# A change to a kernel

A Trainium2 kernel in Tile. Each change is traced through the code before it is run; then its result is given, and at the end why.

## The inputs

From the reference program:

~~~python
D_MODEL = 1024
BATCH = 1
SEQ = 256
DEPTH = 2
N_HEADS_A = 8
HEAD_DIM_A = 64
KV_LATENT = 256
IDX_HEADS = 8
IDX_DIM = 64
TOPK_MAX = 256
Q_BLOCK = 128
SSM_D_INNER = 1024
SSM_HEADS = 16
SSM_HEAD_DIM = SSM_D_INNER // SSM_HEADS
SSM_GROUPS = 2
SSM_STATE = 128
SSM_CONV = 4
SSM_CHUNK = 128
SC_WIDTH = D_MODEL
SC_CONV = 3
D_FF = -(-8 * D_MODEL // (3 * 256)) * 256
EPS = 1e-6
A_SIZES = (N_HEADS_A * HEAD_DIM_A, KV_LATENT, IDX_HEADS * IDX_DIM, IDX_DIM, IDX_HEADS)
B_SIZES = (SSM_D_INNER, SSM_D_INNER + 2 * SSM_GROUPS * SSM_STATE, SSM_HEADS)
D_IN_EVEN = sum(A_SIZES) + sum(B_SIZES)
D_OUT_EVEN = N_HEADS_A * HEAD_DIM_A + SSM_D_INNER
DEPTH_2 = 1
HEAD_DIM = 64
FOX_HEADS = 8
SWA_HEADS = 8
SWA_KV_HEADS = 2
SWA_GROUP = SWA_HEADS // SWA_KV_HEADS
WINDOW = 128
ROPE_THETA = 10000.0
N_GROUPS = 8
EXPERTS_PER_GROUP = 8
N_EXPERTS = N_GROUPS * EXPERTS_PER_GROUP
TOP_K = 2
D_EXPERT = D_MODEL // 2
MOE_BLOCK = 128
FOX_W = FOX_HEADS * HEAD_DIM
N_IN = sum(IN_SPLITS)
def setup_inputs(seed=0):
    out = dict(first_inputs(seed))
    for name, value in second_inputs(seed + 1).items():
        if name != "x":
            out[name + "_2"] = value
    return out
def setup_inputs(seed=0):
    import zlib
    import numpy as np
    out = dict(_drawn_inputs(seed))
    spreads = {}
    factors = {'l0_kv_norm': 5.283,
     'l1_ffn_norm': 3.944,
     'b_gate_2': 8.0,
     'attn_sinks_2': 5.156,
     'b_group_2': 8.0,
     'b_expert_2': 7.894,
     'l0_conv_b': 2.671,
     'l0_ssm_norm': 3.369}
    for name, (base, spread) in spreads.items():
        noise = np.random.default_rng([zlib.crc32(name.encode()), seed]).standard_normal(out[name].shape)
        drawn = base * np.exp(spread * noise) if base else spread * noise
        out[name] = __import__('jax').numpy.asarray(drawn.astype(out[name].dtype))
    for name, factor in factors.items():
        out[name] = (out[name] * factor).astype(out[name].dtype)
    return out
~~~

## The kernel

This version passes the check below. Parts that the changes do not touch are left out, as marked.

~~~python
from contextlib import ExitStack
import itertools
import numpy as np
import concourse.bass as bass
import concourse.tile as tile
from concourse import mybir
F32 = mybir.dt.float32
F32R = mybir.dt.float32r
BF16 = mybir.dt.bfloat16
I32 = mybir.dt.int32
AF = mybir.ActivationFunctionType
ALU = mybir.AluOpType
AX = mybir.AxisListType
PSUM = bass.MemoryType.PSUM
P = 128
T = 256
D = 1024
KT = D // P
# ... lines 19 to 25 left out
NE = 64
# ... lines 27 to 30 left out
NLATE1 = 10
NSLOT = 11
HURRY = 40
NWARM = 20
# ... lines 35 to 44 stand in the diff
    ("tri", 128), ("ones", 128), ("invf", 32), ("part8", 3), ("head8", 8),
    ("g_ffn0", 8), ("g_c1", 8), ("c1w", 24), ("g_ffn1", 8), ("g_attn2", 8),
    ("g_final", 8), ("bgate", 16), ("bforget", 8), ("sinks", 8),
]
# ... lines 49 to 52 left out
def offsets(cols):
    at, o = {}, 0
    for n, w in cols:
# ... lines 56 to 64 left out
HALVES = (((0, 512), (512, 1024)),) * 2
QUARTERS = (0, 256), (512, 768), (256, 512), (768, 1024)
class Turn:
    units = HALVES
    def __init__(self, net, gain, head=None):
        self.net, self.gain = net, gain
        self.head = lambda: head and head(self)
        self.xh = net.xt.tile([P, KT, T], F32R, tag="xh", name="xh")
        self.xl = net.xt.tile([P, KT, T], F32R, tag="xl", name="xl")
        self.ss = net.sm.tile([P, 2], F32, tag="ss", name="ss")
    def part(self, b, cols):
        net, nc = self.net, self.net.nc
        k0, k1 = (c // P for c in cols)
        ps = net.flip(b, range(k0, k1))
        ks, dst, n = slice(k0, k1), slice(b * P, b * P + P), k1 - k0
        xg = net.xt.tile([P, 4, P], F32, tag="xg", name="xg", bufs=2)[:, :n]
        nc.vector.tensor_tensor(xg, ps, self.gain[:, ks, None].to_broadcast([P, n, P]), op=ALU.mult)
        nc.scalar.activation(self.xh[:, ks, dst], xg, AF.Copy)
        nc.vector.tensor_tensor(self.xl[:, ks, dst], xg, self.xh[:, ks, dst].bitcast(F32), op=ALU.subtract)
    def use(self, b, cols):
        pass
    def done(self, b):
        self.net.square(self.ss, b)
    def rstd(self):
        return self.net.rstd_of(self.net.sm, self.ss, 2, D, "rstd")
class FinalTurn(Turn):
    def __init__(self, net):
        super().__init__(net, net.gain2)
        self.ss2 = net.sm.tile([P, 2], F32, tag="ss", name="ss2")
# ... lines 94 to 96 left out
        self.net.nc.vector.tensor_tensor(x, x, self.net.fn, op=ALU.mult)
        self.net.square(self.ss2, b)
class Routing:
    units = HALVES[0], QUARTERS
    def head(self):
        pass
    def __init__(self, net):
        self.net, mp = net, net.moe
        self.wr = net.wr
# ... lines 106 to 122 stand in the diff
        net, nc = self.net, self.net.nc
        if not cols[0]:
            self.ps[b] = net.wk()
# ... lines 126 to 161 stand in the diff
        self.dbg = dbg or {}
        self.ringslot = None
    def dump(self, name, ap):
        if name in self.dbg:
            self.nc.sync.dma_start(self.dbg[name], ap)
    def c(self, name, a=0, b=None):
        cst, (o, w) = next((t, at[name]) for t, at in ((self.kept, KO), (self.cst, DO), (self.cst0, LO)) if name in at)
        return cst[:, o + a:o + (w if b is None else b)]
# ... lines 170 to 172 left out
    def chunk(self, src, n=1024):
# ... lines 174 to 180 left out
        hi = self.parts.tile([P, 1024], F32R, tag="whi", name="whi")
        lo = self.parts.tile([P, 1024], F32R, tag="wlo", name="wlo")
        nc.scalar.activation(hi[:, :n], raw[:, :n], AF.Copy)
        nc.vector.tensor_tensor(lo[:, :n], raw[:, :n], hi[:, :n].bitcast(F32), op=ALU.subtract)
        return hi, lo
    def mm3(self, ps, sh, sl, mh, ml, start, stop, **kw):
        mm = self.nc.tensor.matmul
        mm(ps, sh, mh, start=start, stop=False, **kw)
        mm(ps, sh, ml, start=False, stop=False, **kw)
        mm(ps, sl, mh, start=False, stop=stop, **kw)
    def acc(self):
        return self.psA.tile([P, 512], F32, tag="acc", name="acc")
    def wk(self):
        return self.psB.tile([P, 512], F32, tag="wk", name="wk")
    def btype(self, srcs, xh, xl, first=None, ps=None):
        ps = self.acc() if ps is None else ps
# ... lines 197 to 202 left out
    def rstd_of(self, pool, x, n, width, name):
        nc = self.nc
        r = pool.tile([P, n], F32, tag=name, name=name) if isinstance(name, str) else name
        nc.vector.tensor_scalar(r, x, 1.0 / width, EPS, op0=ALU.mult, op1=ALU.add)
        nc.gpsimd.tensor_tensor(r, r, self.mhalf[:, :n], op=ALU.pow)
        return r
    def row_of(self, cols, dst):
        n = len(cols)
        ps = self.wk()
        for i, col in enumerate(cols):
            self.nc.tensor.matmul(ps[:, i * P:(i + 1) * P], col.to_broadcast([P, P]), self.c("ident"),
                                  start=True, stop=True)
        self.nc.scalar.copy(dst, ps[:, :n * P])
    def out_chunk(self, src, accs, yh, yl, kt, first):
        hi, lo = self.chunk(src)
        for b in range(2):
            for half in range(2):
                sl = slice(half * 512, half * 512 + 512)
                self.mm3(accs[b][half], yh[:, kt, b * P:b * P + P], yl[:, kt, b * P:b * P + P],
                         hi[:, sl], lo[:, sl], first, False)
    def residual(self, accs, b, cols, scale=None):
        nc, (c0, c1) = self.nc, cols
# ... lines 225 to 229 left out
    def out_last(self, srcs, ys, accs, first, turn, scale=None, loaded=None):
        parts = [self.chunk(src) for src in srcs]
        if loaded:
            loaded()
        units = turn.units if turn else HALVES
        for b in range(2):
            for cols in units[b]:
                half, n, sl = cols[0] // 512, 0, slice(*cols)
                for (hi, lo), (yh, yl, kt) in zip(parts, ys):
                    self.mm3(accs[b][half][:, cols[0] - 512 * half:cols[1] - 512 * half],
                             yh[:, kt, b * P:b * P + P], yl[:, kt, b * P:b * P + P],
                             hi[:, sl], lo[:, sl], first and n == 0, n == len(ys) - 1,
                             skip_group_check=cols[0] % 512 > 0)
# ... lines 243 to 252 left out
        for cols in units[1]:
# ... lines 254 to 262 left out
        junk = self.xt.tile([P, D], BF16, tag="xg", name="junk", bufs=2)
        self.nc.scalar.activation(junk, self.x[:, b], AF.Square, accum_out=ss[:, b:b + 1])
    def flip(self, b, ks):
        ps = self.wk()
        for i, k in enumerate(ks):
            self.nc.tensor.transpose(ps[:, i * P:i * P + P], self.x[:, b, k * P:k * P + P], self.c("ident"))
        return ps[:, :P * len(ks)].rearrange("p (k t) -> p k t", t=P)
    def parts16(self, pool, ps, mask, n, name):
# ... lines 271 to 273 left out
        rest = pool.tile([3 * n, T], F32, name=name + "_r")
        nc.vector.tensor_copy(b[0], ps)
        nc.vector.tensor_tensor(rest, ps, b[0], op=ALU.subtract)
# ... lines 277 to 282 left out
    def rows(self, rstd):
        rb = self.sm.tile([P, T], F32, tag="rb", name="rb")
        self.row_of([rstd[:, 0:1], rstd[:, 1:2]], rb)
        return rb
# ... lines 287 to 289 left out
    def attend(self, pool, b, qT, kT, v, vcol, mask, oh, ol, bias=None, sinks=None):
# ... lines 291 to 307 left out
        def softmax(hs, rows, ps):
# ... lines 309 to 314 left out
            pt = pool.tile([P, 2, T], F32, tag="at_p", name="at_p", bufs=4)
# ... lines 316 to 326 left out
        def values(pairs):
            pTs = []
            for hs, rows, pt in pairs:
                tp = self.wk()
                for j in range(2):
                    for s in range(nb):
                        i = j * nb + s
                        nc.tensor.transpose(tp[:, i * P:i * P + P], pt[:, j, s * P:s * P + P], self.c("ident"))
                pT = pool.tile([P, 4, P], F32, tag="at_pT", name="at_pT", bufs=3)
                nc.scalar.copy(pT[:, :2 * nb].rearrange("p a t -> p (a t)"), tp[:, :2 * nb * P])
                pTs.append(pT)
            for j in range(2):
                for s in range(nb):
                    for (hs, rows, _), pT in zip(pairs, pTs):
                        h = hs[j]
                        nc.tensor.matmul(oT[rows, (h // 2) * P:(h // 2) * P + P], v[:, s, vcol(h):vcol(h) + 64],
                                         pT[:, j * nb + s], start=s == 0, stop=s == nb - 1)
        done = [scores(q4) for q4 in range(2)]
        oT = self.wk()
# ... lines 346 to 349 left out
        nc.scalar.activation(oh[:, :4, dst], o3, AF.Copy)
        nc.vector.tensor_tensor(ol[:, :4, dst], o3, oh[:, :4, dst].bitcast(F32), op=ALU.subtract)
    def begin(self, ctx, dense):
        tc = self.tc
        kp = ctx.enter_context(tc.tile_pool(name="kept", bufs=1))
        self.psB = ctx.enter_context(tc.tile_pool(name="psB", bufs=4, space=PSUM))
        self.kept = kp.tile([P, NKEPT], F32, name="kept")
        self.kept16 = kp.tile([P, NKEPT16], BF16, name="kept16")
        self.mhalf = kp.tile([P, 4], F32, name="mhalf")
# ... lines 359 to 365 stand in the diff
        self.m_swa = cp.tile([P, T], BF16, name="m_swa")
    def load_consts(self, op):
        nc, d = self.nc, self.d
        nc.sync.dma_start(self.cst, d["cst"])
# ... lines 370 to 372 left out
        nc.vector.tensor_scalar(self.negI, self.c("ident"), -BIG, None, op0=ALU.mult)
# ... lines 374 to 380 left out
    def layer0(self, turn):
        tc, nc, d = self.tc, self.nc, self.d
        with ExitStack() as ctx:
            op = ctx.enter_context(tc.tile_pool(name="l0", bufs=1))
            xh = self.xt.tile([P, KT, T], F32R, tag="xh", name="xh")
            xl = self.xt.tile([P, KT, T], F32R, tag="xl", name="xl")
# ... lines 387 to 391 left out
            nc.scalar.activation(warm, self.mhalf, AF.Copy)
            idle = op.tile([P, 256], BF16, name="idle")
            nc.vector.memset(idle, 0.0)
            self.busy(idle, NWARM, idle[:, :P])
            g0 = []
            for q in range(4):
                if q % 2 == 0:
                    xr = self.ring.tile([P, 1024], F32, tag="raw", name="xr")
                sl = slice(q % 2 * 512, q % 2 * 512 + 512)
# ... lines 401 to 412 left out
            ss = self.sm.tile([P, 2], F32, tag="ss", name="ss")
            self.square(ss, 0)
            junk = self.xt.tile([P, D], BF16, tag="xg", name="junk", bufs=2)
            nc.vector.scalar_tensor_tensor(junk, self.x[:, 1], 1.0, self.x[:, 1], op0=ALU.mult, op1=ALU.mult,
                                           accum_out=ss[:, 1:2])
            rstd = self.rstd_of(self.sm, ss, 2, D, "rstd")
# ... lines 419 to 432 left out
            with tc.tile_pool(name="dsa", bufs=1) as dp:
# ... lines 434 to 456 left out
                    junk = self.xt.tile([P, D], BF16, tag="xg", name="junk", bufs=2)
                    nc.scalar.activation(junk[:, :256], ckv[:, b], AF.Square, accum_out=ssk[:, b:b + 1])
                nc.vector.tensor_tensor(ikT, accs[2][:, :T], rb, op=ALU.mult)
                rk = self.rstd_of(self.sm, ssk, 2, 256, "rk")
# ... lines 461 to 551 left out
        ps = self.wk()
# ... lines 553 to 559 left out
        ps = self.wk()
# ... lines 561 to 611 left out
    def mamba(self, ctx, xs, zs, cb, dt, decays, yah, yal, turn):
        tc, nc, d, cv = self.tc, self.nc, self.d, self.cv
        mp = ctx.enter_context(tc.tile_pool(name="mam", bufs=1))
# ... lines 615 to 621 left out
                    nc.tensor.transpose(ps[:, i * P:i * P + P], xs[:, g * 4 + i, b * P:b * P + P], self.c("ident"))
# ... lines 623 to 628 left out
        ss = mp.tile([P, 4], F32, name="ssg")
# ... lines 630 to 661 left out
        def project(c0, uh, ul, k0, scale, turn=None):
# ... lines 663 to 678 left out
        nc.scalar.activation(e, t, AF.Exp, scale=-1.0)
# ... lines 680 to 701 left out
    def ffn(self, turn, w, nxt):
        tc, nc, d = self.tc, self.nc, self.d
        with tc.tile_pool(name="ffn", bufs=2) as fp:
            rstd = turn.rstd()
# ... lines 706 to 751 left out
            last = step(new)
# ... lines 753 to 756 left out
    def layer1(self, turn, nxt):
        tc, nc, d = self.tc, self.nc, self.d
        with tc.tile_pool(name="l1", bufs=2) as lp:
# ... lines 760 to 795 left out
    def angles(self, pool):
# ... lines 797 to 801 left out
        cs = self.cpool.tile([P, 2, 2, 32], F32, name="cs")
# ... lines 803 to 817 left out
        self.cs = cs
# ... lines 819 to 828 left out
    def mixer(self, turn):
        tc, nc, d = self.tc, self.nc, self.d
        gates_pool = tc.tile_pool(name="b2", bufs=1)
        with gates_pool as gp:
# ... lines 833 to 835 left out
            with tc.tile_pool(name="att2", bufs=1) as ap:
                xh, xl = turn.xh, turn.xl
                r1, ss = turn.rstd(), turn.ss2
# ... lines 839 to 888 left out
                        nc.tensor.transpose(tp[:, i * P:i * P + P], ro[:, i * P:i * P + P], self.c("ident"))
# ... lines 890 to 931 left out
            for i in range(2):
                for s in range(2):
                    if i == 0 and s == 1:
                        self.slot(NMID - 1, mid[NMID - 1])
                    for j in range(2):
# ... lines 937 to 939 left out
                        for m in range(2):
                            c0 = m * P
# ... lines 942 to 946 left out
                for j in range(2):
                    sl = slice(4 * i + 2 * j, 4 * i + 2 * j + 2)
                    g = gates[0][:, sl]
                    nc.vector.tensor_tensor(g, g, gates[1][:, sl], op=ALU.add)
                    nc.scalar.activation(mh[:, sl], g, AF.Copy)
                    nc.vector.tensor_tensor(ml[:, sl], g, mh[:, sl].bitcast(F32), op=ALU.subtract)
# ... lines 953 to 957 left out
        last = range(8 - NLAST, 8)
        self.out_last([d["b2_out"][c] for c in last], [(mh, ml, c) for c in last], accs, False, turn,
# ... lines 960 to 962 left out
    def slot(self, i, t=None):
# ... lines 964 to 967 left out
        parts = 4 if i == 3 * NE - 1 else 1
        n = 4096 // parts
        for c in range(parts):
            self.nc.sync.dma_start(t[:, c * n:c * n + n], self.d["wx"][e, w, :, c * n:c * n + n])
        self.pieces[i] = t
    def open_moe(self):
        self.moe = self.outer.enter_context(self.tc.tile_pool(name="moe", bufs=1, side="right", reuse_waits="tile"))
        self.wr = self.moe.tile([P, KT, 72], F32, name="wr")
        self.nc.sync.dma_start(self.wr, self.d["w_rout"])
# ... lines 977 to 989 stand in the diff
        for i in ids:
            self.slots[i] = pool
            tiles[i] = pool.tile([P, 4096], F32, tag=f"w{i}", name=f"w{i}")
# ... lines 993 to 1000 left out
    def route(self, rp, lg):
# ... lines 1002 to 1004 left out
        nc.vector.tensor_reduce(gm[:, :, 0], lg[:, :, :8], axis=AX.X, op=ALU.max)
        grp = self.take(rp, lg[:, :, :8], gm, "grp")
        t4 = rp.tile([P, 2, 8, 8], F32, name="t4")
        sel = rp.tile([P, 2, 8], F32, name="rsel")
        for b in range(2):
            nc.vector.scalar_tensor_tensor(t4[:, b], grp[:, b, :, None].to_broadcast([P, 8, 8]), TAKEN,
                                           lg[:, b, 8:].rearrange("p (g j) -> p g j", g=8),
                                           op0=ALU.is_equal, op1=ALU.mult)
        nc.vector.tensor_reduce(sel, t4.rearrange("p b g j -> p b j g"), axis=AX.X, op=ALU.add)
        top = rp.tile([P, 2, 8], F32, name="top")
        v12 = rp.tile([P, 2, 8], F32, name="v12")
        for b in range(2):
            nc.vector.max(top[:, b], sel[:, b])
        self.busy(self.x[:, 0, :256], 2, top.rearrange("p b j -> p (b j)"))
# ... lines 1019 to 1029 left out
        rk = rp.tile([P, 2, NE], F32, name="rk")
        ps = self.wk()
# ... lines 1032 to 1036 left out
        self.rk = rk
        self.dump("rk", rk)
        self.chosen = lg, gm, grp, sel, top, ex, og4, eb
    def gates(self, rp):
        nc = self.nc
        lg, gm, grp, sel, top, ex, og4, eb = self.chosen
# ... lines 1043 to 1053 left out
        rev = self.c("rev")
        for b in range(2):
            nc.vector.scalar_tensor_tensor(o1[:, b], sel[:, b], top[:, b, 0:1], rev, op0=ALU.is_equal, op1=ALU.mult)
        nc.vector.tensor_reduce(ix, o1, axis=AX.X, op=ALU.max)
# ... lines 1058 to 1073 left out
        gt = rp.tile([P, 2, NE], F32, name="gt")
# ... lines 1075 to 1078 left out
        self.gt = gt
        self.dump("gt", gt)
        ps = self.wk()
        for b in range(2):
            nc.tensor.matmul(ps[:NE, 0:1], eb[:, b], self.c16("ones", 0, 1), start=b == 0, stop=b == 1)
        thr = rp.tile([NE, 7], F32, name="thr")
        more = rp.tile([NE, 1], F32, name="more")
        more16 = rp.tile([NE, 1], BF16, name="more16")
        nc.vector.tensor_scalar(thr, self.c("iota4", 0, 7)[:NE], 32.0, None, op0=ALU.mult)
        nc.vector.tensor_scalar(thr, thr, ps[:NE, 0:1], 0.0, op0=ALU.is_lt, op1=ALU.add, accum_out=more)
        nc.vector.tensor_copy(more16, more)
        ps = self.wk()
        mb = more16.to_broadcast([NE, P])
        nc.tensor.matmul(ps[:, :NE], mb, self.c16("stri")[:NE, :NE], start=True, stop=True)
        nc.tensor.matmul(ps[:, NE:2 * NE], mb, self.c16("tri")[:NE, :NE], start=True, stop=True)
        self.ends = rp.tile([P, NE], F32, name="ends")
        nc.vector.tensor_copy(self.ends, ps[:, NE:2 * NE])
        key = rp.tile([P, 2, NE], F32, name="key")
        kv = rp.tile([P, 2, NE], F32, name="kv")
        nc.vector.scalar_tensor_tensor(key, ps[:, None, :NE].to_broadcast([P, 2, NE]), 32.0, self.rk,
                                       op0=ALU.mult, op1=ALU.add)
        nc.vector.tensor_scalar(kv, self.rk, 33.0, None, op0=ALU.is_ge)
        nc.vector.scalar_tensor_tensor(key, key, -32.0, kv, op0=ALU.add, op1=ALU.mult)
        for i in range(2):
            nc.vector.tensor_tensor(kv, key, es[i], op=ALU.mult)
            nc.vector.tensor_reduce(self.keys[:, i], kv, axis=AX.X, op=ALU.add)
        self.nmore = rp.tile([1, 1], I32, name="nmore")
        nc.vector.tensor_copy(self.nmore, self.ends[0:1, NE - 1:NE])
    def gather(self, dest, sel, n):
        nc = self.nc
        per = 512 // n
        for j0 in range(0, 8, per):
# ... lines 1111 to 1145 stand in the diff
        p5 = pt[:, :256].rearrange("p (f g n) -> p f g n", f=2, g=2)
        sl = pool.tile([P, 2, 64], F32, tag="sl", name="sl", bufs=2)
        nc.scalar.activation(sl, p5[:, :, 0], AF.Silu)
# ... lines 1149 to 1191 stand in the diff
                    nc.tensor.matmul(ps[32 * c:32 * c + 32, :256], xe[:, j, e % 4 * 32:e % 4 * 32 + 32],
                                     w13[j // 4][:, o:o + 256], start=j == 0, stop=j == 7,
                                     tile_position=(0, 32 * c))
        for e in range(NE):
            last = e == NE - 1
            if e % 4 == 0:
                xe = self.moe.tile([P, 8, P], F32, tag="xe", name="xe", bufs=2)
                if e:
                    gather(e, 4, xe)
                else:
                    gather(0, 1, xe[:, :, :32])
            if e not in h1:
                up(e)
            if e == 0:
# ... lines 1206 to 1216 stand in the diff
                self.busy(h.rearrange("p f n -> p (f n)"), 8)
            if last:
                self.finish(mp, h, w2, dg, fn)
                break
            ps = self.wk()
# ... lines 1222 to 1231 stand in the diff
            if e == NE // 2 - 1:
                self.further(mp)
            if e == NE - 3:
                s = (3 * NE - NSLOT) % NSLOT
                fn = self.slots[s].tile([P, 4096], F32, tag=f"w{s}", name="fn2")[:, :D]
                for half in range(2):
                    g = self.c("g_fin2", 4 * half, 4 * half + 4)
                    self.row_of([g[:, k:k + 1] for k in range(4)], fn[:, half * 512:half * 512 + 512])
    def busy(self, rhs, n, lhs=None):
        lhs = self.c("ident") if lhs is None else lhs
        ps = self.wk()[:lhs.shape[-1], :rhs.shape[-1]]
        for _ in range(n):
            self.nc.tensor.matmul(ps, lhs, rhs, start=True, stop=True)
    def down(self, ps, h, w2, k, c):
        o = c * 1024 + k * 256
        self.nc.tensor.matmul(ps[32 * c:32 * c + 32, :256], h[:, k % 2, (k // 2) * 32:(k // 2) * 32 + 32],
                              w2[:, o:o + 256], start=k == 0, stop=k == 3, tile_position=(0, 32 * c))
    def further(self, mp):
# ... lines 1250 to 1254 left out
        with tc.If(n > 0), tc.For_i(0, n, 1):
            ne = mp.tile([1, NE], F32, name="ne")
# ... lines 1257 to 1259 left out
            nc.vector.tensor_copy(ei, ef)
            r = nc.sync.value_load(ei[0:1, 0:1], min_val=0, max_val=NE - 1)
            io = mp.tile([P, P], F32, name="io")
            c32 = mp.tile([P, 1], F32, name="c32")
# ... lines 1264 to 1282 stand in the diff
                    w = mp.tile([P, 512], F32, tag="mw", name="mw")
                    src = d["wx"][bass.ds(r, 1), j // 4].rearrange("e p n -> p (e n)")
                    o = i * 2048 + j % 4 * 512
                    nc.sync.dma_start(w, src[:, o:o + 512])
# ... lines 1287 to 1293 stand in the diff
                for i in range(2):
                    w = mp.tile([P, 512], F32, tag="mw", name="mw")
                    nc.sync.dma_start(w.rearrange("p (c n) -> p c n", c=2), src[:, 2 * i:2 * i + 2, k])
                    for c in (2 * i, 2 * i + 1):
                        nc.tensor.matmul(ps[32 * c:32 * c + 32, :256],
# ... lines 1299 to 1305 stand in the diff
        nc = self.nc
        fn = fn.rearrange("p (c n) -> p c n", c=4)
# ... lines 1308 to 1314 stand in the diff
            ps = self.wk()
            for k in range(4):
                for c in range(c0, c1):
                    self.down(ps, h, w2, k, c)
            nc.vector.tensor_copy(y[32 * c0:32 * c1], ps[32 * c0:32 * c1, :256])
        def add(c0, c1):
            self.combine(y, dT, range(c0, c1), True)
            for c in range(c0, c1):
                for b in range(2):
                    junk = mp.tile([P, 256], BF16, tag="junkf", name="junkf", bufs=2)
                    nc.scalar.activation(junk, res[c][b], AF.Square, accum_out=ss[:, b, c:c + 1])
                if c < 3:
                    for b in range(2):
                        nc.vector.tensor_tensor(os[b][:, c], res[c][b], fn[:, c], op=ALU.mult)
# ... lines 1329 to 1332 left out
        nc.vector.tensor_reduce(s2, ss, axis=AX.X, op=ALU.add)
        r = self.rstd_of(mp, s2, 2, D, "rf")
        def scale(b, c0, c1):
            o = os[b][:, c0:c1]
            if b:
                nc.scalar.activation(o, o, AF.Copy, scale=r[:, 1:2])
            else:
                nc.vector.tensor_scalar(o, o, r[:, 0:1], None, op0=ALU.mult)
        for c0 in (0, 2):
            for b in range(2):
                if c0:
                    scale(b, 2, 3)
# ... lines 1345 to 1348 left out
                nc.sync.dma_start(self.out[b * P:b * P + P, 256 * c0:256 * c0 + 512], os[b][:, c0:c0 + 2].rearrange("p c n -> p (c n)"))
def build(tc, d, out, dbg=None):
    net = Net(tc, d, out, dbg)
    with ExitStack() as ctx:
        net.outer = ctx
        with ExitStack() as dense:
            net.begin(ctx, dense)
            net.xt = dense.enter_context(tc.tile_pool(name="xt", bufs=1))
            with ExitStack() as bufs2:
                net.xt = bufs2.enter_context(tc.tile_pool(name="xt", bufs=1))
                with ExitStack() as accs:
                    net.psA = accs.enter_context(tc.tile_pool(name="psA", bufs=4, space=PSUM))
                    with ExitStack() as bufs:
                        net.ring = bufs.enter_context(tc.tile_pool(name="ring", bufs=6))
                        net.parts = bufs.enter_context(tc.tile_pool(name="parts", bufs=6))
# ... lines 1364 to 1371 left out
                    net.parts = bufs2.enter_context(tc.tile_pool(name="parts2", bufs=3, reuse_waits="tile"))
                    net.open_slots("early", range(NEARLY))
                    net.ringslot = net.open_slots("ringslot", [NRING], False)[NRING]
                    net.turns = itertools.cycle(range(4))
                    rt = net.mixer(turn)
                psR = ctx.enter_context(tc.tile_pool(name="psR", bufs=1, space=PSUM))
                net.res = [psR.tile([P, 512], F32, name=f"res{c}") for c in range(4)]
# ... lines 1379 to 1389 stand in the diff
                                        net.x[:, :, 256 * c:256 * c + 256], start=True, stop=False,
                                        skip_group_check=True)
        net.open_slots("late", range(NLATE1, NSLOT))
        net.moe2 = ctx.enter_context(tc.tile_pool(name="moe2", bufs=1, side="right", reuse_waits="tile"))
        net.experts()
def b_tiles(w):
    n = w.shape[1] // P
    return np.ascontiguousarray(w.reshape(KT, P, n, P).transpose(2, 1, 0, 3).reshape(n, P, 1024))
def a_tiles(w, m=512):
    n = w.shape[1] // m
    return np.ascontiguousarray(w.reshape(4, 2, P, n, m).transpose(3, 0, 2, 1, 4).reshape(4 * n, P, 2 * m))
def o_tiles(w):
    return np.ascontiguousarray(w.reshape(-1, P, 1024))
def kcols(g):
    return g.reshape(-1, P).T
def rep(v):
    return np.broadcast_to(v.reshape(1, -1), (P, v.size))
def layouts(i):
    f = np.float32
    d = {}
    d["x"] = np.ascontiguousarray(i["x"].reshape(2, P, D).transpose(1, 0, 2))
    d["xT"] = np.ascontiguousarray(i["x"].reshape(T, KT, P).transpose(2, 1, 0).reshape(P, KT * T))
# ... lines 1412 to 1415 left out
    cst = {
        "ident": np.eye(P, dtype=f), "tri": (k <= l).astype(f), "stri": (k < l).astype(f),
# ... lines 1418 to 1421 left out
        "rev": rep(np.arange(8, 0, -1, dtype=f)), "iota4": rep(np.tile(np.arange(1, 33, dtype=f), 4)),
        "g_fin2": kcols(i["final_norm_2"]), "invf": rep(f(10000.0) ** (-half * f(2.0) / f(64))),
        "kvn": kcols(i["l0_kv_norm"]),
        "convw": i["l0_conv_w"].reshape(4, 12, P).transpose(2, 1, 0).reshape(P, 48),
        "convb": kcols(i["l0_conv_b"]), "ssmn": kcols(i["l0_ssm_norm"]),
        "dch": kcols(np.repeat(i["l0_D"], 64)),
        "g_ffn0": kcols(i["l0_ffn_norm"]), "g_c1": kcols(i["l1_conv_norm"]),
# ... lines 1429 to 1435 stand in the diff
        "sinks": rep(i["attn_sinks_2"][0]),
        "brout": np.concatenate([rep(i["b_group_2"][0]), rep(i["b_expert_2"][0])], 1),
    }
    for name, cols in (("kept", KEPT_COLS), ("cst", DENSE_COLS), ("cst0", L0_COLS)):
        d[name] = np.ascontiguousarray(np.concatenate([cst[n].reshape(P, w) for n, w in cols], 1), dtype=f)
    d["g_attn0"] = np.ascontiguousarray(kcols(i["l0_attn_norm"]))
# ... lines 1442 to 1446 left out
    d["w_ukv"] = np.ascontiguousarray(np.stack(
        [i["l0_w_uk"].transpose(2, 0, 1).reshape(2, P, 512), i["l0_w_uv"].transpose(1, 0, 2).reshape(2, P, 512)]
    ).transpose(2, 0, 1, 3).reshape(P, 2048))
    d["l0_out"] = o_tiles(i["l0_out_w"])
    for n in ("l0", "l1"):
        gu = np.concatenate([i[n + "_w_gate"].reshape(D, NSTEP, 256), i[n + "_w_up"].reshape(D, NSTEP, 256)], 2)
        d[n + "_gu"], d[n + "_gu_b"] = a_tiles(gu[:, 0]), b_tiles(gu[:, 1:].reshape(D, -1))
# ... lines 1454 to 1457 left out
    d["pos"] = np.ascontiguousarray(i["positions_2"].reshape(2, P).T)
# ... lines 1459 to 1464 left out
    d["b2_proj"] = np.concatenate(
        [np.ascontiguousarray(i[n][0].reshape(4, P, 4, 256).transpose(2, 1, 0, 3).reshape(4, P, 1024))
         for n in ("w_proj_fox_2", "w_proj_swa_2")], 0)
    d["b2_out"] = o_tiles(i["w_out_2"][0])
    wr = np.concatenate([i["w_group_2"][0], i["w_expert_2"][0]], 1)
    d["w_rout"] = np.ascontiguousarray(wr.reshape(KT, P, 72).transpose(1, 0, 2))
# ... lines 1471 to 1477 stand in the diff
def kernel(**inputs):
    import concourse.bacc as bacc
    from concourse.bass_utils import run_bass_kernel_spmd
    arrays = layouts({n: np.asarray(a) for n, a in inputs.items()})
# ... lines 1482 to 1484 left out
    out = nc.dram_tensor("out_y", (T, D), F32, kind="ExternalOutput").ap()
# ... lines 1486 to 1488 left out
    return r.results[0]["out_y"].reshape(1, T, D)
~~~

## The check

Each version is built for the chip and then run in the instruction-level simulator with its race detector on. The run must end, and the outputs must be finite and agree with the reference within bounds. A version can fail by a data race, a semaphore race, a deadlock, NaN or inf, wrong values, a read of memory that it has not written, or a refusal by the build. The simulator fills memory that was never written with NaN and refuses most reads of bytes that still belong to an earlier tile. Tile gives a tile its slot at its first write; tiles of one tag take their slots in the order in which the code first writes them, while other ready work may be reordered; a deadlock over slots is found when the kernel is built. The race detector takes semaphore waits and drains, with what follows from them, as order. Queue order serves between TensorE's matmuls and transposes, except in the row-tile case below; on another engine it does not order a compute instruction's write after an earlier compute instruction's read, whatever the distance. It also counts as data races, when nothing orders them, two engines on one PSUM bank and 32-partition quadrant, reads included; two matmuls from different row tiles of one tiling mode into one bank and quadrant; and two Pool instructions in which different Q7 cores both read or both write the same 16 partitions, the cores being counted from each operand's start partition. A wait on an engine's compute instruction covers its earlier compute instructions. Most reads of SBUF or PSUM bytes last written under another tensor's name are refused, padding included.

## Change 1, to the kernel above

~~~diff
--- before.py
+++ after.py
@@ -35,10 +35,11 @@
 ORDER = "c4 c5 b0 b1 c6 a0 c7 c8 a1 c9 d0 d1 z0 z1 z2 z3"
 DBANK = "wk"
 NLAST = 3
+WIDE = range(4, NE - 2)
 MAGIC = 1.5 * 2.0 ** 23
 TWO_PI = (6.28125, 0.0019350051879882812, 2 * np.pi - 6.28125 - 0.0019350051879882812)
 KEPT_COLS = [
-    ("ident", 128), ("iota4", 128), ("rev", 8), ("g_ffn2", 8), ("g_moe", 8), ("g_fin2", 8), ("brout", 72),
+    ("ident", 128), ("iota4", 128), ("rev", 8), ("g_ffn2", 8), ("g_fin2", 8), ("brout", 72),
 ]
 KEPT16 = [("tri", 128), ("stri", 128), ("ones", 128)]
 DENSE_COLS = [
@@ -106,17 +107,17 @@
         net.nc.vector.tensor_tensor(self.wr, self.wr, net.c("g_ffn2")[:, :, None].to_broadcast([P, KT, 72]),
                                     op=ALU.mult)
         net.keys = mp.tile([P, 2, 2], F32, name="keys")
-        self.rstd = mp.tile([P, 2], F32, name="rstd3")
+        net.rstd3 = mp.tile([P, 2], F32, name="rstd3")
         self.ss = mp.tile([P, 2], F32, name="ss3")
         self.lg = mp.tile([P, 2, 72], F32, name="lg")
         self.xT = [mp.tile([P, KT, P], F32, tag="xe", name="xT3", bufs=2) for _ in range(2)]
-        self.ps, self.rest = {}, {}
+        self.ps = {}
     def part(self, b, cols):
         net, nc = self.net, self.net.nc
         k0, k1 = (c // P for c in cols)
         ps = net.flip(b, range(k0, k1))
         if b:
-            self.flipped = nc.vector.tensor_copy(self.xT[b][:, k0:k1], ps)
+            nc.vector.tensor_copy(self.xT[b][:, k0:k1], ps)
         else:
             nc.scalar.copy(self.xT[b][:, k0:k1], ps)
     def use(self, b, cols):
@@ -126,36 +127,12 @@
         for k in range(cols[0] // P, cols[1] // P):
             self.last = nc.tensor.matmul(self.ps[b][:, :72], self.xT[b][:, k], self.wr[:, k],
                                          start=k == 0, stop=k == KT - 1)
-        if not b:
-            self.rows(0, cols)
-            self.rows2(0, cols)
     def done(self, b):
         net, nc = self.net, self.net.nc
         net.square(self.ss, b)
-        rstd = net.rstd_of(net.moe, self.ss[:, b:b + 1], 1, D, self.rstd[:, b:b + 1])
-        if b:
-            with net.tc.issue_after(self.flipped.ins):
-                for cols in self.units[1]:
-                    self.rows(1, cols)
+        rstd = net.rstd_of(net.moe, self.ss[:, b:b + 1], 1, D, net.rstd3[:, b:b + 1])
         nc.vector.scalar_tensor_tensor(self.lg[:, b], self.ps[b][:, :72], rstd, net.c("brout"),
                                        op0=ALU.mult, op1=ALU.add)
-    def rows(self, b, cols):
-        net, nc = self.net, self.net.nc
-        c0, c1 = cols
-        x = net.x[:, b, c0:c1].rearrange("p (q j) -> p j q", j=8)
-        if b:
-            rest = self.xT[0][:, c0 // P:c1 // P].rearrange("p k t -> p (k t)")
-        else:
-            rest = net.xt.tile([P, 512], F32, tag="xg", name="rest", bufs=2)
-        rest = self.rest[b, cols] = rest.rearrange("p (j q) -> p j q", j=8)
-        g = net.xg[b][0][:, :, c0 // 8:c1 // 8]
-        nc.scalar.activation(g, x, AF.Copy)
-        nc.vector.tensor_tensor(rest, x, g, op=ALU.subtract)
-    def rows2(self, b, cols):
-        nc, rest = self.net.nc, self.rest[b, cols]
-        g = [t[:, :, cols[0] // 8:cols[1] // 8] for t in self.net.xg[b]]
-        nc.scalar.activation(g[1], rest, AF.Copy)
-        nc.vector.tensor_tensor(g[2], rest, g[1], op=ALU.subtract)
 class Net:
     def __init__(self, tc, d, out, dbg=None):
         self.tc, self.nc, self.d, self.out = tc, tc.nc, d, out
@@ -359,7 +336,7 @@
         cp = dense.enter_context(tc.tile_pool(name="const", bufs=1))
         self.cpool = cp
         self.sm = dense.enter_context(tc.tile_pool(name="small", bufs=2))
-        self.x = cp.tile([P, 2, D], F32, name="x")
+        self.x = kp.tile([P, 2, D], F32, name="x")
         self.cst = cp.tile([P, NDENSE], F32, name="cst")
         self.negI = cp.tile([P, P], BF16, name="negI")
         self.m_causal = cp.tile([P, T], BF16, name="m_causal")
@@ -977,13 +954,6 @@
     def late_slots(self):
         self.open_slots("mid2", range(NMID, NRING))
         self.slot(NRING, self.ringslot)
-        self.rows0 = self.outer.enter_context(
-            self.tc.tile_pool(name="rows0", bufs=1, side="right", reuse_waits="tile"))
-        self.xg = {}
-        self.row_tiles(self.rows0, 0, range(3))
-        self.row_tiles(self.rows0, 1, range(1))
-    def row_tiles(self, pool, b, parts):
-        self.xg.setdefault(b, []).extend(pool.tile([P, 8, P], BF16, name=f"xg{b}{i}") for i in parts)
     def open_slots(self, name, ids, now=True):
         pool = self.outer.enter_context(self.tc.tile_pool(name=name, bufs=1, side="right", reuse_waits="tile"))
         tiles = {}
@@ -1111,35 +1081,15 @@
             ps = self.wk()
             for j in range(j0, min(8, j0 + per)):
                 for b in range(2):
-                    for i in range(3):
-                        nc.tensor.matmul(ps[:, (j - j0) * n:(j - j0) * n + n], self.xg[b][i][:, j], sel[:, b],
-                                         start=b + i == 0, stop=b + i == 3)
+                    nc.tensor.matmul(ps[:, (j - j0) * n:(j - j0) * n + n], self.x[:, b, j * P:j * P + P], sel[:, b],
+                                     start=b == 0, stop=b == 1)
             m = min(8, j0 + per) - j0
             nc.vector.tensor_tensor(dest[:, j0:j0 + m], ps[:, :m * n].rearrange("p (j n) -> p j n", j=m),
-                                    self.c("g_moe", j0, j0 + m)[:, :, None].to_broadcast([P, m, n]), op=ALU.mult)
-    def split_rstd(self, pool, rstd):
+                                    self.c("g_ffn2", j0, j0 + m)[:, :, None].to_broadcast([P, m, n]), op=ALU.mult)
+    def activate(self, pool, ps):
         nc = self.nc
-        self.rs3 = pool.tile([P, 2, 3], BF16, name="rs3")
-        rest = pool.tile([P, 2], F32, name="rs_rest")
-        nc.vector.tensor_copy(self.rs3[:, :, 0], rstd)
-        nc.vector.tensor_tensor(rest, rstd, self.rs3[:, :, 0], op=ALU.subtract)
-        nc.vector.tensor_copy(self.rs3[:, :, 1], rest)
-        nc.vector.tensor_tensor(self.rs3[:, :, 2], rest, self.rs3[:, :, 1], op=ALU.subtract)
-    def factors(self, sel, n):
-        nc = self.nc
-        ps = self.wk()
-        for e in range(n):
-            for b in range(2):
-                for c in range(4):
-                    nc.tensor.matmul(ps[32 * c:32 * c + 32, 3 * e:3 * e + 3], sel[:, b, 32 * e:32 * e + 32],
-                                     self.rs3[:, b], start=b == 0, stop=b == 1, tile_position=(0, 32 * c))
-        rs = self.moe2.tile([P, 4], F32, tag="rs", name="rs", bufs=3)[:, :n]
-        nc.vector.tensor_reduce(rs, ps[:, :3 * n].rearrange("p (e i) -> p e i", i=3), axis=AX.X, op=ALU.add)
-        return rs
-    def activate(self, pool, ps, rs):
-        nc = self.nc
-        a = pool.tile([P, 256], F32, tag="a", name="a", bufs=2)
-        nc.scalar.activation(a, ps[:, :256], AF.Copy, scale=rs)
+        a = pool.tile([P, 512], F32, tag="a", name="a", bufs=1)[:, :256]
+        nc.scalar.copy(a, ps[:, :256])
         pt = self.wk()
         for hf in range(2):
             nc.tensor.transpose(pt[:, hf * P:hf * P + P], a[:, hf * P:hf * P + P], self.c("ident"))
@@ -1149,43 +1099,65 @@
         h = pool.tile([P, 2, 64], F32, tag="h", name="h", bufs=2)
         nc.vector.tensor_tensor(h, p5[:, :, 1], sl, op=ALU.mult)
         return h
+    def activate2(self, pool, ps):
+        nc = self.nc
+        a = pool.tile([P, 512], F32, tag="a", name="a", bufs=1)[:64]
+        nc.scalar.copy(a, ps[:64])
+        pt = self.wk()
+        for k in range(4):
+            nc.tensor.transpose(pt[:, k * 64:k * 64 + 64], a[:, k * P:k * P + P], self.c("ident")[:64, :64])
+        p4 = pt[:, :256].rearrange("p (c f g n) -> p g f c n", c=2, f=2, g=2)
+        sl = pool.tile([P, 2, 64], F32, tag="sl", name="sl", bufs=2)
+        h = pool.tile([P, 2, 64], F32, tag="h", name="h", bufs=2)
+        s4, h4 = (t.rearrange("p f (c n) -> p f c n", c=2) for t in (sl, h))
+        nc.scalar.activation(s4, p4[:, 0], AF.Silu)
+        nc.vector.tensor_tensor(h4, p4[:, 1], s4, op=ALU.mult)
+        return h
     def spread(self, pool, dg):
         nc = self.nc
         ps = self.wk()
         for b in range(2):
             nc.tensor.transpose(ps[:, b * P:b * P + P], dg[:, b], self.c("ident"))
-        dT = pool.tile([P, T], F32, tag="dT", name="dT", bufs=2)
+        dT = pool.tile([P, T], F32, tag="dT", name="dT", bufs=1)
         nc.scalar.copy(dT, ps[:, :T])
         return dT
-    def combine(self, y, dT, cs=range(4), last=False, busy=0):
+    def combine(self, y, dT, cs=range(4), last=False):
         nc = self.nc
         for b in range(2):
             for c in cs:
                 r = slice(32 * c, 32 * c + 32)
                 nc.tensor.matmul(self.res[c][:, b * 256:b * 256 + 256], dT[r, b * P:b * P + P], y[r], start=False,
                                  stop=last and b == 1, tile_position=(32 * c, 0), skip_group_check=True)
-                if busy and c % 2:
-                    self.busy(y, busy)
-    def sel(self, e, n):
-        sel = self.moe2.tile([P, 2, P], BF16, tag="sel", name="sel", bufs=2)[:, :, :32 * n]
-        i32 = self.c("iota4", 0, 32)
-        for b in range(2):
-            self.nc.vector.tensor_tensor(sel[:, b].rearrange("p (e s) -> p e s", e=n),
-                                         i32[:, None, :].to_broadcast([P, n, 32]),
-                                         self.rk[:, b, e:e + n, None].to_broadcast([P, n, 32]), op=ALU.is_equal)
-        return sel
+    def combine4(self, y4, dT):
+        for c in range(4):
+            for b in range(2):
+                self.nc.tensor.matmul(self.res[c][:, b * 256:b * 256 + 256], dT[:, b * P:b * P + P],
+                                      y4[:, c * 256:c * 256 + 256], start=False, stop=False, skip_group_check=True)
+    def picks(self, dest, e, n, factor):
+        for b in range(2):
+            for i in range(n):
+                self.nc.vector.tensor_scalar(dest[:, b, 32 * i:32 * i + 32], self.c("iota4", 0, 32),
+                                             self.rk[:, b, e + i:e + i + 1], factor(b, e + i),
+                                             op0=ALU.is_equal, op1=ALU.mult)
     def experts(self):
         tc, nc, d = self.tc, self.nc, self.d
         mp = self.moe2
-        rs, h1 = {}, {}
+        h1 = {}
         def gather(e, n, xe):
-            sel = self.sel(e, n)
+            sel = mp.tile([P, 2, P], F32, tag="sel", name="sel", bufs=1)[:, :, :32 * n]
+            self.picks(sel, e, n, lambda b, e: self.rstd3[:, b:b + 1])
             self.gather(xe, sel, 32 * n)
-            f = self.factors(sel, n)
-            rs.update({e + i: f[:, i:i + 1] for i in range(n)})
         def up(e):
             h1[e] = ps = self.wk()
             w13 = [self.pieces.pop(3 * e + w) for w in range(2)]
+            if e in WIDE:
+                for j in range(8):
+                    for c in range(2):
+                        o = c * 2048 + (j % 4) * 512
+                        nc.tensor.matmul(ps[32 * c:32 * c + 32], xe[:, j, e % 4 * 32:e % 4 * 32 + 32],
+                                         w13[j // 4][:, o:o + 512], start=j == 0, stop=j == 7,
+                                         tile_position=(0, 32 * c))
+                return
             for j in range(8):
                 for c in range(4):
                     o = (c // 2) * 2048 + (j % 4) * 512 + (c % 2) * 256
@@ -1206,11 +1178,19 @@
                 gather(1, 3, xe[:, :, 32:])
                 self.gates(self.rt)
             w2 = self.pieces.pop(3 * e + 2)
-            dg = mp.tile([P, 2, P], F32, tag="dg", name="dg", bufs=2)
-            for b in range(2):
-                nc.vector.tensor_scalar(dg[:, b], self.c("iota4"), self.rk[:, b, e:e + 1], self.gt[:, b, e:e + 1],
-                                        op0=ALU.is_equal, op1=ALU.mult)
-            h = self.activate(mp, h1[e], rs[e])
+            if e % 4 == 0:
+                n = min(4, NE - 1 - e)
+                dg = mp.tile([P, 2, P], F32, tag="dg", name="dg", bufs=1)
+                if n < 4:
+                    nc.vector.memset(dg, 0.0)
+                self.picks(dg, e, n, lambda b, e: self.gt[:, b, e:e + 1])
+                y4 = mp.tile([P, D], F32, tag="y4", name="y4", bufs=1)
+            if last:
+                dg = mp.tile([P, 2, P], F32, tag="dg", name="dg", bufs=1)
+                for b in range(2):
+                    nc.vector.tensor_scalar(dg[:, b], self.c("iota4"), self.rk[:, b, e:e + 1],
+                                            self.gt[:, b, e:e + 1], op0=ALU.is_equal, op1=ALU.mult)
+            h = (self.activate2 if e in WIDE else self.activate)(mp, h1[e])
             if e == 0:
                 up(1)
             if e == NE - 2:
@@ -1222,10 +1202,11 @@
             for k in range(4):
                 for c in range(4):
                     self.down(ps, h, w2, k, c)
-            y = mp.tile([P, 256], F32, tag="y", name="y", bufs=2)
-            nc.vector.tensor_copy(y, ps[:, :256])
-            dT = self.spread(mp, dg)
-            self.combine(y, dT, busy=e == NE - 2)
+            for c in range(4):
+                copy = nc.vector.tensor_copy if c % 2 else nc.scalar.copy
+                copy(y4[32 * (e % 4):32 * (e % 4) + 32, 256 * c:256 * c + 256], ps[32 * c:32 * c + 32, :256])
+            if e % 4 == 3 or e == NE - 2:
+                self.combine4(y4, self.spread(mp, dg))
             for i2 in range(3 * e, 3 * e + 3):
                 if i2 + NSLOT < 3 * NE:
                     self.slot(i2 + NSLOT)
@@ -1264,19 +1245,19 @@
             nc.vector.tensor_scalar(c32, ci, 32.0, None, op0=ALU.mult)
             nc.vector.tensor_scalar(io, self.c("iota4"), c32, None, op0=ALU.add)
             nc.vector.tensor_scalar(ci, ci, 1.0, None, op0=ALU.add)
-            sel = mp.tile([P, 2, 32], BF16, name="msel")
-            dg = mp.tile([P, 2, P], F32, tag="dg", name="mdg", bufs=2)
+            sel = mp.tile([P, 2, 32], F32, name="msel")
+            dg = mp.tile([P, 2, P], F32, name="mdg")
             tt = mp.tile([P, P], F32, name="mtt")
             for b in range(2):
                 k1, k2 = (self.keys[:, i, b:b + 1] for i in range(2))
                 nc.vector.tensor_scalar(sel[:, b], io[:, :32], k1, None, op0=ALU.is_equal)
                 nc.vector.scalar_tensor_tensor(sel[:, b], io[:, :32], k2, sel[:, b], op0=ALU.is_equal, op1=ALU.add)
+                nc.vector.tensor_scalar(sel[:, b], sel[:, b], self.rstd3[:, b:b + 1], None, op0=ALU.mult)
                 nc.vector.tensor_scalar(dg[:, b], io, k1, self.pr[:, 0, b:b + 1], op0=ALU.is_equal, op1=ALU.mult)
                 nc.vector.tensor_scalar(tt, io, k2, self.pr[:, 1, b:b + 1], op0=ALU.is_equal, op1=ALU.mult)
                 nc.vector.tensor_tensor(dg[:, b], dg[:, b], tt, op=ALU.add)
             xe = mp.tile([P, 8, 32], F32, name="mxe")
             self.gather(xe, sel, 32)
-            rs = self.factors(sel, 1)
             ps = self.wk()
             for j in range(8):
                 for i in range(2):
@@ -1287,7 +1268,7 @@
                     for c in (2 * i, 2 * i + 1):
                         nc.tensor.matmul(ps[32 * c:32 * c + 32, :256], xe[:, j], w[:, c % 2 * 256:c % 2 * 256 + 256],
                                          start=j == 0, stop=j == 7, tile_position=(0, 32 * c))
-            h = self.activate(mp, ps, rs)
+            h = self.activate(mp, ps)
             ps = self.wk()
             for k in range(4):
                 src = d["wx"][bass.ds(r, 1), 2].rearrange("e p (c k n) -> p (e c) k n", c=4, k=4)
@@ -1299,7 +1280,7 @@
                                          h[:, k % 2, (k // 2) * 32:(k // 2) * 32 + 32],
                                          w[:, c % 2 * 256:c % 2 * 256 + 256], start=k == 0, stop=k == 3,
                                          tile_position=(0, 32 * c))
-            y = mp.tile([P, 256], F32, tag="y", name="y", bufs=2)
+            y = mp.tile([P, D], F32, tag="y4", name="y", bufs=1)[:, :256]
             nc.vector.tensor_copy(y, ps[:, :256])
             self.combine(y, self.spread(mp, dg))
     def finish(self, mp, h, w2, dg, fn):
@@ -1308,7 +1289,7 @@
         os = [self.moe.tile([P, 4, 256], F32, tag="xe", name="o", bufs=2) for _ in range(2)]
         ss = mp.tile([P, 2, 4], F32, name="ssf")
         s2 = mp.tile([P, 2], F32, name="s2f")
-        y = mp.tile([P, 256], F32, tag="y", name="y", bufs=2)
+        y = mp.tile([P, D], F32, tag="y4", name="y", bufs=1)[:, :256]
         dT = self.spread(mp, dg)
         res = [[self.res[c][:, b * 256:b * 256 + 256] for b in range(2)] for c in range(4)]
         def down(c0, c1):
@@ -1379,11 +1360,6 @@
             net.open_slots("late1", range(NMID2, NLATE1))
             net.rt = ctx.enter_context(tc.tile_pool(name="rt", bufs=1, side="right", reuse_waits="tile"))
             net.route(net.rt, rt.lg)
-            net.row_tiles(net.rt, 1, range(1, 3))
-            with tc.issue_after(net.routed.ins):
-                for cols in rt.units[1]:
-                    rt.rows2(1, cols)
-                net.split_rstd(net.rt, rt.rstd)
             for c in range(4):
                 with tc.issue_after(net.ranked.ins if c == 3 else rt.last.ins):
                     tc.nc.tensor.matmul(net.res[c].rearrange("p (b n) -> p b n", b=2), net.c("ident"),
@@ -1429,7 +1405,7 @@
         "c1w": i["l1_conv_w"].reshape(3, 8, P).transpose(2, 1, 0).reshape(P, 24),
         "g_ffn1": kcols(i["l1_ffn_norm"]), "g_attn2": kcols(i["attn_norm_2"][0]),
         "g_final": kcols(i["final_norm"]), "bgate": kcols(i["b_gate_2"][0].reshape(-1)),
-        "g_ffn2": kcols(i["ffn_norm_2"][0]), "g_moe": i["ffn_norm_2"][0].reshape(P, 8),
+        "g_ffn2": kcols(i["ffn_norm_2"][0]),
         "part16": (r[:, None] // 16 == np.arange(3)).astype(f), "head16": (r[:, None] % 16 == np.arange(16)).astype(f),
         "part8": (r[:, None] // 8 == np.arange(3)).astype(f), "head8": -(r[:, None] % 8 == np.arange(8)).astype(f),
         "dtb": rep(i["l0_dt_bias"]), "alog": rep(i["l0_A_log"]), "bforget": rep(i["b_forget_2"][0]),
@@ -1471,7 +1447,7 @@
     wx = d["wx"] = np.empty((NE, 3, P, 4096), f)
     for w in range(2):
         for k, n in enumerate(("w1_2", "w3_2")):
-            rows = i[n][0].reshape(NE, P, 8, 512)[:, :, 4 * w:4 * w + 4]
+            rows = i[n][0].reshape(NE, 8, P, 512)[:, 4 * w:4 * w + 4].transpose(0, 2, 1, 3)
             wx[:, w, :, 2048 * k:2048 * k + 2048] = rows.reshape(NE, P, 2048)
     wx[:, 2] = i["w2_2"][0].reshape(NE, 4, P, 4, 256).transpose(0, 2, 3, 1, 4).reshape(NE, P, 4096)
     return d
~~~

### Trace

1. Hunks in order.
- `WIDE = range(4, 62)`; `g_moe` leaves `kept`.
- `Routing`: `net.rstd3` [P,2] in `moe`; `rows`, `rows2`, `rest` removed.
- `self.x` moves from `const` to `kept`.
- `rows0`, `xg`, `row_tiles` removed.
- `gather`: fp32 matmuls from `self.x`, two per j, gain `g_ffn2`; `split_rstd`, `factors` removed.
- `activate`: tag `a` [P,512], bufs=1, plain copy; new `activate2`.
- `dT` bufs=1; new `combine4`, `picks`; `sel` fp32, bufs=1.
- `up`: 512-wide branch for WIDE.
- `dg` bufs=1, once per four experts; `y4` [P,1024], bufs=1; memset when n<4.
- Four PSUM copies into `y4`; `combine4` at `e % 4 == 3 or e == NE - 2`.
- `further`: `msel` fp32 scaled by `rstd3`; `mdg` gets its own tag; `y` takes tag `y4`.
- `finish`: `y` takes tag `y4`.
- `build`: `rows2` block removed; `layouts`: w1/w3 rows reordered.

2. `self.x` lifetime. `gather` now reads `self.x[:, b, j*P:j*P+P]` inside `experts`, after `dense` has closed. `self.x = kp.tile(...)` sits in `kept`, entered on `ctx`, which stays open through `net.experts()`. The residual is seeded into `net.res` by the identity matmul and `combine` adds into PSUM only, so `x` keeps the value the experts need.

3. Feature order. Gather chunk j has out partition p = feature j·128+p. `g_ffn2 = kcols(...)` is `reshape(-1,P).T`, so column j, row p is g[j·128+p]. Weights: `reshape(NE, 8, P, 512)[:, 4w:4w+4].transpose(0,2,1,3)` puts row (4w+jj)·128+p at partition p, columns 2048k+512jj. For j=5: `w13[1]`, offset 512, row 640+p. All three agree.

4. The rstd factor. `picks` writes `(iota == rk) * rstd3`, a per-token scalar, into `sel`. Each slot column has one token at most, so xe is x·rstd·g. `rstd3[:, b]` is written by `rstd_of` in `done(b)`, in `moe`, before `route`. Both pointer scalars are fp32, and both matmul operands are fp32. For n=4: `per = 512 // 128 = 4`, two `wk` banks, each group opens and closes over b=0,1 before the next `start`. For n=96: per=5, 480 columns. No open group is cleared.

5. WIDE `up`. `ps[32c:32c+32]` is [32,512] fp32, one bank, quadrants 0 and 1, separate groups. c=0 reads w1 (`o = 0 + (j%4)*512`), c=1 reads w3. `activate2` copies `ps[:64]`, all written. Transpose k gives `pt[:, 64k + r]`, k = 2c+f, r = 32g+n. So `h4[p, f, c, n]` holds hidden unit (2c+f)·128+p. `down` reads `h[:, k % 2, (k//2)*32:...]` against w2 rows k·128+p: f = k%2, c = k//2. This matches. In `activate`, `p5` with g over 64 partitions gives chunk c·256+f·128+p, the same layout.

6. `y4` writes. ScalarE (c=0,2) and VectorE (c=1,3) read one `wk` bank in quadrants c, all different. The Trainium skill, page "PSUM — Partial Sum Buffer", states that different quadrants of one bank may be accessed together, while the same bank and quadrant collide. Input starts at 32c, output at 32(e%4): single-input, 32 partitions, quadrant-aligned starts. The Trainium skill does not say whether the build accepts the shifted copy; this stays a small open risk.

7. Row tiles. `combine4` uses full K=128 matmuls into `res[c]`; `combine` in `further` and `finish` uses row tile 32c into bank `res[c]`, one row tile per bank. The check's row-tile rule concerns one tiling mode, so queue order serves here.

8. Slots with bufs=1. Tag `y4`: group e=28..31 is released after `combine4` at e=31, and only then `further` (`e == NE // 2 - 1`) takes `y`. `mdg` has its own tag. `dT` is written and read within each call. `sel` for e=4 is written before `dg` of e=4, which waits for `spread` at e=3, earlier in program order. At e=63 the new `dg` waits for `spread` at e=62. Tag `a` is read by its own transposes. No cycle appears. `wk` (4 banks): at e=0, `h1[1]` is held while `down` and `activate` rotate through the others; fewer `wk` tiles are taken than before, as `factors` is gone.

9. Space. `moe2` per partition gains `y4` 4096 against `y` 2048, `mdg` 1024, `msel` +128; it loses 1024 each on `dg` and `dT`; `a` and `sel` are unchanged at 2048 and 1024. `kept` gains 8 KiB that `const` loses; 12 KiB of `xg` tiles leave. The total cannot be formed from the printed lines; the net in the expert phase is a decrease.

10. `y4` coverage, by hand. e=0..3: rows 0:32, 32:64, 64:96, 96:128, then `combine4`. e=28..31: the same. e=60: `n = min(4, 63 - 60) = 3`, a new `y4` tile. e=60 writes rows 0:32, e=61 rows 32:64, e=62 rows 64:96. At `e == NE - 2` the call `self.combine4(y4, self.spread(mp, dg))` reads `y4[:, c*256:c*256+256]` on all 128 partitions. Who writes rows 96:128 of this tile? e=63 takes `if last: self.finish(...); break` before the copies, and in any case comes after this read. The only memset is `nc.vector.memset(dg, 0.0)`, which covers `dg`, not `y4`.

11. Consequence. With bufs=1 the slot is the one the e=56 group used, so rows 96:128 hold expert 59's output, written under the earlier `y4` tile. The zero columns 96:128 of `dg` make rows 96:128 of `dT` zero, so arithmetic would give 0 × finite. The access is still a read of bytes that belong to an earlier tile, which the simulator refuses. The first such read is the matmul c=0, b=0 of `combine4` at e=62. Both tiles carry the name `y4`; if the two were treated as one tensor the read would be harmless, but each `mp.tile` call makes a new tile.

12. Remaining places. `picks(dg, 60, 3, ...)` fills columns 0:96 after the memset, and Tile orders the two on the tile. `finish` writes `y[32*c0:32*c1]` before `combine` reads the same rows. In `further`, `a[:, :256]` and `y[:, :256]` are read only where written. The removed `issue_after` blocks carried queue placement only; data waits come from tile dependencies. `xT[0]` loses its second use as `rest`, so its `xe` slot frees earlier.

13. Weighing. Layouts, gains, banks and slots hold. The open build risks (shifted copies, space during the dense phase) are possible but not shown. The read of `y4` rows 96:128 at e=62 occurs on every schedule. The forecast is a refused read of memory that still holds an earlier tile's data, in the last `combine4`.

Verdict before the run: it reads memory that it has not written, or goes out of bounds (chance of passing: 10 in 100).

### Result

The version read memory that it had not written, or went out of bounds.

~~~text
RuntimeError: Attempt to read data for sbuf tensor y4_13552 (id: 1652) accessed memory that's potentially conflicting with
  - y4_13280 (line 1187, 
~~~

## Trying a fix

Steps 10 and 11 found this fault: `y4_13552` is likely the tile opened at e=60, and `y4_13280`, created at line 1187, the e=56 one; the message is cut there. A repair must write rows 96:128 under the new tile before `combine4`.

~~~diff
--- before.py
+++ after.py
@@ -1186,4 +1186,6 @@
                 self.picks(dg, e, n, lambda b, e: self.gt[:, b, e:e + 1])
                 y4 = mp.tile([P, D], F32, tag="y4", name="y4", bufs=1)
+                if n < 4:
+                    nc.vector.memset(y4[32 * n:], 0.0)
             if last:
                 dg = mp.tile([P, 2, P], F32, tag="dg", name="dg", bufs=1)
~~~

At e=60 n is 3, so the memset writes rows 96:128 over all 1024 columns, and e=60 to 62 write the rest. The read then finds only bytes of the new tile, and zero weights meet zeros. The first write waits for the e=59 `combine4`, which stands earlier, so no slot cycle arises, and no space is added. The remaining risk is a second fault in `finish` or in the output values, which the refusal would have hidden. Chance of passing: 86 in 100.

The patched version passed the check.

The run confirms that with rows 96:128 written the version ends and its values agree; nothing was run on a chip. The patch cures the fault: every row that the last `combine4` reads is written under its own tile. It adds one 32-row memset behind the e=59 `combine4` and gives up no part of the change. The match of `y4_13552` and `y4_13280` to groups stays likely. The words "must write rows 96:128" went too far: a last `combine4` that used only rows 0:96 of `dT` and `y4` would not read the unwritten rows either (not tried).

## Why change 1 failed

The deciding rule comes from the message and the check: most reads of bytes last written under an earlier tile are refused, this matmul's among them, whatever factor the bytes are multiplied by. Before the change `nc.vector.tensor_copy(y, ps[:, :256])` filled all 128 rows for each expert of the loop but the last, which goes through `finish`.

By the code only the checker objects: zero rows of `dT` multiply expert 59's output, which adds nothing while that output is finite (not run on a chip).

The trace in hindsight. Steps 10 and 11 decided it, by the right cause.

Step 8 is false in "at e=0, `h1[1]` is held while `down` and `activate` rotate": `activate` for e=0 precedes `up(1)`, so after `up(1)` only `down` takes a bank in that trip.

The results settle three doubts: the build accepts the shifted copies (step 6), space suffices (steps 9 and 13), and two tiles named `y4` count as different (step 11). The patched version confirms layouts and slots in the simulator.

Step 2 (`x` unchanged), step 4 (one token per slot column) and step 12 (order inside `finish`) rested on left-out lines. The trace named no second fault, and the patched version showed none.

To carry over. When per-item results are batched into one tile that a matmul reads whole, count the rows written in the last, short group. Zeros in the other operand do not make the read of the unwritten rows acceptable to the check.
